# A change to a kernel

A Trainium2 kernel in raw Bass. Each change is traced through the code before it is run; then its result is given, and at the end why.

## The inputs

From the reference program:

~~~python
D_MODEL = 1024
BATCH = 1
SEQ = 256
DEPTH = 2
MEM_LEN = 256
EPS = 1e-6
N_EVEN = (DEPTH + 1) // 2
N_ODD = DEPTH // 2
MLSTM_HEADS = 4
MLSTM_DQK = 64
MLSTM_DV = 128
MLSTM_CHUNK = 64
GATE_SOFTCAP = 15.0
SB_HEADS = 4
SB_DH = 128
SB_BLOCK = 128
GDN_HEADS = 8
GDN_DK = 128
GDN_DV = 128
GDN_CONV = 4
GDN_CHUNK = 64
XA_HEADS = 4
XA_DH = D_MODEL // XA_HEADS
D_FF = 4 * D_MODEL
ML_QK = MLSTM_HEADS * MLSTM_DQK
ML_V = MLSTM_HEADS * MLSTM_DV
SB_W = SB_HEADS * SB_DH
AB_SIZES = (ML_QK, ML_QK, ML_V, ML_V, MLSTM_HEADS, MLSTM_HEADS, SB_W, SB_W, SB_W)
AB_IN = sum(AB_SIZES)
AB_OUT = ML_V + SB_W
GDN_QK = GDN_HEADS * GDN_DK
GDN_VW = GDN_HEADS * GDN_DV
GDN_CONV_CH = 2 * GDN_QK + GDN_VW
C_SIZES = (GDN_CONV_CH, GDN_VW, GDN_HEADS, GDN_HEADS)
C_IN = sum(C_SIZES)
HEAD_DIM = 64
ROPE_DIM = HEAD_DIM // 4
ROPE_THETA = 500000.0
N_FOX_HEADS = 8
N_DSA_HEADS = 8
N_MOBA_HEADS = D_MODEL // HEAD_DIM
DSA_KV_RANK = 128
DSA_NOPE_DIM = HEAD_DIM - ROPE_DIM
DSA_V_DIM = HEAD_DIM
def setup_inputs(seed=0):
    out = dict(first_inputs(seed))
    for name, value in second_inputs(seed + 1).items():
        if name != "x":
            out[name + "_2"] = value
    return out
def setup_inputs(seed=0):
    import zlib
    import numpy as np
    out = dict(_drawn_inputs(seed))
    spreads = {}
    factors = {'ab_b_i': 8.0,
     'ab_head_gain': 5.139,
     'c_head_gain': 6.787,
     'xa_norm': 8.0,
     'mem_norm': 8.0,
     'attn_norm_2': 5.035,
     'ffn_norm_2': 4.976,
     'final_norm_2': 2.839,
     'g_ckv_2': 8.0,
     'conv_b_2': 8.0}
    for name, (base, spread) in spreads.items():
        noise = np.random.default_rng([zlib.crc32(name.encode()), seed]).standard_normal(out[name].shape)
        drawn = base * np.exp(spread * noise) if base else spread * noise
        out[name] = jnp.asarray(drawn.astype(out[name].dtype))
    for name, factor in factors.items():
        out[name] = (out[name] * factor).astype(out[name].dtype)
    return out
~~~

## The kernel

This version passes the check below. Parts that the changes do not touch are left out, as marked.

~~~python
from contextlib import ExitStack
import numpy as np
import concourse.bass as bass
from concourse import mybir
F32 = mybir.dt.float32
F32R = mybir.dt.float32r
I32 = mybir.dt.int32
ACT = mybir.ActivationFunctionType
ALU = mybir.AluOpType
AX = mybir.AxisListType.X
P = 128
T = 256
TT = T // P
D = 1024
C = D // P
EPS = 1e-6
# ... lines 17 to 22 left out
BANKS = 4
ML_H, SB_H, GD_H, XA_H, FOX_H, DSA_H, IDX_H, MOBA_H = 4, 4, 8, 4, 8, 8, 4, 16
FF = 4096
FF2 = 2816
FF2_C = FF2 // P
TOPK = 64
# ... lines 29 to 52 left out
    at = 0
# ... lines 54 to 63 left out
    at = 0
# ... lines 65 to 73 left out
class Counts:
    def __init__(self, eng, sems):
        self.eng, self.sems, self.seen = eng, sems, {}
    def expect(self, name, n=1):
        self.seen[name] = self.seen.get(name, 0) + n
        return self.seen[name]
    def more(self, name, n=1):
        self.eng.wait_ge(self.sems(name), self.expect(name, n))
def build_program(nc, panels, consts_in, smalls_in, x_in, mem_in, pos_in, out):
    with ExitStack() as ctx:
        def sb(name, shape, dt=F32):
            return ctx.enter_context(nc.sbuf_tensor(name, shape, dt))
        sems = {}
        def sem(name):
            if name not in sems:
                sems[name] = ctx.enter_context(nc.semaphore(name))
            return sems[name]
        def sb_over(name, over, shape, dt, over_dt):
            with nc.sbuf_tensor(over, shape, over_dt) as other:
                pass
            return sb(name, shape, dt), other
        ring_hi = sb("ring_hi", [P, RING, PANEL * P], F32R)
        ring, ring_lo = sb_over("ring", "ring_lo", [P, RING, PANEL * P], F32, F32R)
        consts = sb("consts", [P, N_CONST])
        smalls = sb("smalls", [P, N_SMALL])
        xT = sb("xT", [P, C, T])
        x_hi = sb("x_hi", [P, C, T], F32R)
        x_lo = sb("x_lo", [P, C, T], F32R)
        memn = sb("memn", [P, C, T])
        sq = sb("sq", [P, C, T])
        scratch, mix_hi = sb_over("scratch", "mix_hi", [P, C, T], F32, F32R)
        mixT, mix_lo = sb_over("mixT", "mix_lo", [P, C, T], F32, F32R)
        WORK = 17208
        work, work_r = sb_over("work", "work_parts", [P, WORK], F32, F32R)
        rstd = sb("rstd", [P, 2, 2 * T])
# ... lines 109 to 114 stand in the diff
        def const(name, rows=P):
            at, n = CONSTS[name]
            return consts[0:rows, at:at + n]
        def small(name, rows=P):
            at, n = SMALLS[name]
            return smalls[0:rows, at:at + n]
        ident, tri, rot = const("ident"), const("tri"), const("rot")
        ones = const("ones")[:, 0:P]
        eps = const("eps")
# ... lines 124 to 132 left out
        def pair(ap):
            return ap.rearrange("p (a b) -> p a b", b=T)
# ... lines 135 to 177 left out
        ev = area(0, 17, T)
        EV_IQ, EV_IK, EV_KR, EV_CKV, EV_DQ, EV_FQ, EV_FK = 0, 2, 3, 4, 5, 9, 13
        fv, dv = (area(4352 + 1040 * i, 2 * 8, 65) for i in range(2))
        dk = area(6432, 4, T)
# ... lines 182 to 188 left out
        iw = area(13056, 2, 4)
        top8 = area(13064, 2, 8)
        rope_tmp = sq[:, 2:4, :]
        mo_q, mo_k, mo_v = area(0, 8, T), area(2048, 8, T), area(4096, 2 * 16, 65)
        mo_diag, mo_norm = area(6176, P), area(6176 + P, TT)
# ... lines 194 to 210 left out
        def _(sp):
            first = CONSTS["ident"][0]
            sp.dma_start(xT[:, :, :], x_in).then_inc(sem("stream_here"), 16)
# ... lines 214 to 220 left out
            sp.dma_start(memn[:, :, :], mem_in).then_inc(sem("memory_here"), 16)
# ... lines 222 to 229 left out
            sp.wait_ge(sem("renewed"), 2 * C)
            sp.dma_start(out, xT[:, :, :]).then_inc(sem("stored"), 16)
            sp.wait_ge(sem("stored"), 16)
        @block.gpsimd
        def _(pool):
# ... lines 235 to 248 left out
        norm_banks = []
        @block.tensor
        def _(pe):
            told = Counts(pe, sem)
            state = {"head": 0, "block": 0, "used": 0, "act": 0, "dve": 0}
            owner = {"act": [], "dve": []}
            def bank(who, freed_by):
                n = state[who]
                state[who] += 1
                if freed_by == "norm_used":
                    norm_banks.append(n)
                if n >= BANKS:
                    name, value = owner[who][n - BANKS]
                    pe.wait_ge(sem(name), value)
                owner[who].append((freed_by, told.expect(freed_by)))
                return (ps_act if who == "act" else ps_dve)[:, n % BANKS, :]
            def mm(o, lhsT, rhs, start, stop, full=None):
                ins = pe.matmul(o, lhsT, rhs, start=start, stop=stop, skip_group_check=True)
                mark(ins, full)
# ... lines 268 to 278 left out
            def project(who, freed_by, src, k_chunks, m_tiles, need=None, skip=(), then=None, after=None):
                for m0 in range(0, m_tiles, 2):
                    o = bank(who, freed_by)
                    for m in range(m0, m0 + 2):
                        half, k = o[:, (m - m0) * T:(m - m0 + 1) * T], 0
                        while k < k_chunks:
                            n, b0 = divmod(state["block"], PANEL)
                            s, blocks = n % RING, min(PANEL - b0, k_chunks - k)
                            state["block"] += blocks
                            if m in skip:
                                pe.wait_ge(sem("lo_made"), 2 * n + 2)
                                state["used"] += 1
                                k += blocks
                                continue
                            arriving = need and m == 0
                            if b0 == 0 and not arriving:
                                pe.wait_ge(sem("hi_made"), n + 1)
                            for i in range(2):
                                for b in range(b0, b0 + blocks):
                                    kk, cols = k + b - b0, slice(b * P, (b + 1) * P)
                                    last = kk == k_chunks - 1
                                    if i == 0:
                                        if arriving:
                                            need(kk)
                                            low_ready(n, b)
                                        mm(half, ring_hi[:, s, cols], src[0][:, kk, :], kk == 0, False)
                                        mm(half, ring_hi[:, s, cols], src[1][:, kk, :], False, False)
                                    if i == 1 and not arriving:
                                        low_ready(n, b)
                                    if i == (0 if arriving else 1):
                                        state["used"] += b == PANEL - 1
                                        full = last and (m == m0 + 1 or m + 1 in skip)
                                        mm(half, ring_lo[:, s, cols], src[0][:, kk, :], False, last,
                                           who if full else None)
                            k += blocks
                    if then and m0 == 0:
                        then()
                    if after:
                        after(m0 // 2)
# ... lines 318 to 337 left out
            def narrow(o, w, src, lo, hi, who=None):
                for k in range(C):
                    mm(o, w[:, k, lo:hi], src[:, k, :], k == 0, k == C - 1, who if k == C - 1 else None)
            def norm_sums(added=0):
                o = bank("act", "norm_used")
                chunks = ([0, 1] if added else []) + list(range(2 * added, C))
                for k in chunks:
                    if k == 0 and added:
                        told.more("squares_added")
                    elif k % 2 == 0:
                        told.more("squared")
                    mm(o[:, 0:T], ones, sq[:, k, :], k == 0, k == chunks[-1], "act" if k == chunks[-1] else None)
            def pairs_of(name):
                def need(k):
                    if k % 2 == 0:
                        told.more(name)
                return need
            x_parts, mix_parts = (x_hi, x_lo), (mix_hi, mix_lo)
# ... lines 356 to 371 left out
                        pe.wait_ge(sem("act_out"), at[h])
# ... lines 373 to 381 left out
            def attend(name, pairs, keys, values, bias=None):
                at = {}
                feats = told.seen.get("mix_lo", 0)
                for s in range(pairs + 4):
# ... lines 386 to 406 left out
                        pe.wait_ge(sem("act_out"), at[p])
# ... lines 408 to 415 left out
                    if s >= 4:
                        p = s - 4
                        pe.wait_ge(sem("head_scaled"), told.seen["head_scaled"] - min(1, pairs + 3 - s))
# ... lines 419 to 423 left out
            def out_project_chunks(feats):
                project("dve", "resid", mix_parts, C, 8, need=lambda k: pe.wait_ge(sem("mix_lo"), feats + k + 1))
# ... lines 426 to 428 left out
            def xa():
                project("dve", "xa_q", x_parts, C, 8, need=pairs_of("stream_parts"),
                        then=lambda: norm_sums(added=4))
                pe.wait_ge(sem("xa_q"), told.seen["xa_q"])
# ... lines 433 to 442 left out
            def mlp(l):
                hidden_from[f"w1_{l}"] = state["dve"] % BANKS
                project("dve", "hidden", x_parts, C, FF // P, need=pairs_of("stream_parts"),
                        then=lambda: norm_sums(added=4))
                at = told.seen["hidden"] - FF // P // 2
                project("dve", "resid", (h_hi, h_lo), FF // P, C,
                        need=lambda k: pe.wait_ge(sem("hidden"), at + k // 2 + 1) if k % 2 == 0 else None)
            def ffn(l):
                hidden_from[f"up{l}"] = state["dve"] % BANKS
                project("dve", "ff_hidden", x_parts, C, 2 * FF2_C, need=pairs_of("stream_parts"),
                        then=lambda: norm_sums(added=4))
                at = told.seen["ff_hidden"] - FF2_C
                project("dve", "resid", (f_hi, f_lo), FF2_C, C,
                        need=lambda k: pe.wait_ge(sem("ff_hidden"), at + k + 1))
# ... lines 457 to 507 left out
            pe.wait_ge(sem("act_out"), sb_at)
# ... lines 509 to 520 left out
            pe.wait_ge(sem("act_out"), told.seen["act_out"])
# ... lines 522 to 538 left out
            project("dve", "resid", mix_parts, C, 8,
                    need=lambda k: told.more("mix_parts", 3 if k == 0 else 1) if k in (0, 2) else None)
# ... lines 541 to 573 left out
            for half in range(2):
# ... lines 575 to 626 left out
                pe.wait_ge(sem("t_ready"), told.seen["t_ready"])
                at = {}
                for hh in range(HALF):
# ... lines 630 to 632 left out
                    at[hh] = told.seen["act_out"]
                for hh in range(HALF):
                    pe.wait_ge(sem("act_out"), at[hh])
                    o = bank("act", "act_out")
                    mm(o[:, 0:P], gd_kd[:, 2 * hh, :], gd_y[:, 2 * hh, :], True, True, "act")
                    at[hh] = told.seen["act_out"]
                for hh in range(HALF):
                    pe.wait_ge(sem("act_out"), at[hh])
# ... lines 641 to 643 left out
                    at[hh] = told.seen["act_out"]
                for hh in range(HALF):
                    h = half * HALF + hh
                    pe.wait_ge(sem("act_out"), at[hh])
# ... lines 648 to 651 left out
            def delta_norms(i):
                for g in {1: (0, 1), 2: (2, 3)}.get(i, ()):
                    pe.wait_ge(sem("osq"), osq_at + 2 * g + 2)
                    mm(bank("act", "norm_used"), ones, sq[:, 2 * g:2 * g + 2, :], True, True, "act")
            osq_at = told.seen["osq"] - GD_H
            memory_side(delta_norms)
# ... lines 658 to 681 stand in the diff
            pe.wait_ge(sem("roped"), told.seen["roped"])
            for t in range(TT):
                for i in range(2):
                    o = bank("act", "idx_relu")
                    r = slice(64 * i, 64 * i + 64)
                    for g in range(2):
                        mm(o[:, g * T:(g + 1) * T], ev[r, EV_IQ + g, t * P:(t + 1) * P], ev[r, EV_IK, :], True,
                           True, "act" if g else None)
            told.more("ckv")
            w_uk, w_uv = small("w_uk_2"), small("w_uv_2")
            for g0 in range(0, 4, 2):
                o = bank("dve", "dsa_keys")
                for j in range(2):
                    mm(o[:, j * T:(j + 1) * T], w_uk[:, (g0 + j) * P:(g0 + j + 1) * P], ckv_n, True, True,
# ... lines 696 to 703 stand in the diff
            told.more("gate_rows")
            def fox_bias(h, o):
                mm(o, sel_r[:, h * P:(h + 1) * P], spread_rows(rows_r), True, False)
            told.more("values_ones", 2)
            told.more("sel_ready")
            feats = attend("fox", FOX_H // 2,
                           lambda p, r: (ev[r, EV_FQ + p, :], ev[r, EV_FK + p, :]),
                           lambda h: [fv[:, k * 8 + h, :] for k in range(2)], bias=fox_bias)
            pe.wait_ge(sem("roped"), told.seen["roped"])
            pe.wait_ge(sem("dsa_keys"), told.seen["dsa_keys"])
            attend("dsa", DSA_H // 2,
                   lambda p, r: (ev[r, EV_DQ + p, :], dk[r, p, :]),
# ... lines 716 to 718 left out
            project("dve", "moba_qk", x_parts, C, 16, need=pairs_of("stream_parts"),
                    then=lambda: norm_sums(added=4))
            for n in range(8):
                rotate((mo_q if n < 4 else mo_k)[:, 2 * (n % 4):2 * (n % 4) + 2, :], n + 1, "moba_qk")
                if n % 2:
                    project_tokens("act", "act_out", x_parts, 1)
            pe.wait_ge(sem("roped"), told.seen["roped"])
            pe.wait_ge(sem("act_out"), told.seen["act_out"])
# ... lines 727 to 733 left out
        def _(act):
            told = Counts(act, sem)
            state = {"n": 0, "norm": 0, "split": 0}
            said, last = {}, []
            def tell(ins, name):
                said[name] = said.get(name, 0) + 1
                ins.then_inc(sem(name), 1)
                last[:] = [name]
            def settle():
                if last:
                    act.wait_ge(sem(last[0]), said[last[0]])
            def step(ins):
                tell(ins, "act_step")
                settle()
            def reach(stage, i=0):
                while state["split"] <= min(FIRST[stage] + i + LEAD, N_PANELS - 1):
                    n = state["split"]
                    state["split"] += 1
                    act.wait_ge(panel_here[n % RING], 16 * (n // RING + 1))
                    tell(act.activation(ring_hi[:, n % RING, :], ring[:, n % RING, :], ACT.Copy), "hi_made")
            def take():
                n = state["n"]
                state["n"] += 1
                settle()
                act.wait_ge(sem("act_full"), n + 1)
                return ps_act[:, n % BANKS, :]
            def copy_out(dst, scale=1.0, name="act_out", cols=2 * T, func=ACT.Copy):
                src = take()[:, 0:cols]
# ... lines 762 to 773 stand in the diff
                log_exp()
                o = take()
                r = rstd[0:rows, state["norm"] % 2, 0:cols]
                state["norm"] += 1
                step(act.activation(r, o[0:rows, 0:cols], ACT.Ln, bias=eps[0:rows, :], scale=mean))
                tell(act.activation(r, r, ACT.Exp, scale=-0.5), "rstd")
            def softmax_heads(heads, drain):
                for s in range(heads + 3):
                    if s < heads:
                        told.more("smax")
                        for t in range(2):
                            ins = act.activation(probs_sb[s % 3][:, t, :], scores_sb[s % 3][:, t, :], ACT.Exp,
                                                 bias=negmax[s % 3][:, t:t + 1], accum_out=rowsum[s % 3][:, t:t + 1])
                        tell(ins, "sexp")
                    if 2 <= s < heads + 2:
                        copy_out(probs_t[(s - 2) % 2], cols=2 * T)
                    if s >= 3:
                        drain(s - 3)
            def attend(pairs, chunk):
                for s in range(pairs + 4):
                    if s < pairs:
                        told.more("pair_max")
                        b = pair_scores[s % 3]
                        for n in range(4):
                            cols = P if n % 2 == 0 else T
                            ins = act.activation(b[:, n, 0:cols], b[:, n, 0:cols], ACT.Exp,
                                                 bias=pair_max[s % 3][:, 4 + n:5 + n])
                        tell(ins, "pair_exp")
                    if 2 <= s < pairs + 2:
                        for i in range(2):
# ... lines 804 to 811 stand in the diff
                step(act.activation(dst, dst, ACT.Exp, scale=-1.0))
                return act.activation(dst, dst, ACT.Ln, bias=1.0)
            def memory_side(l, start, stop):
                for p in range(start, stop):
                    reach(f"xk{l}", 2 * p + 1)
                    copy_out(xk[:, 2 * p:2 * p + 2, :], name="mem_keys")
                if stop == 4:
                    if l:
                        told.more("mixed", 2)
                    for p in range(4):
                        reach(f"xv{l}", 2 * p + 1)
                        copy_out(xv[:, :, p * T:(p + 1) * T], name="mem_values")
            def xa(l):
                reach(f"xq{l}", 1)
                rsqrt(T, 1.0 / D)
                reach(f"xo{l}")
                softmax_heads(XA_H, lambda h: copy_out(mixT[:, 2 * h:2 * h + 2, :], name="mix_out"))
                squares(f"xo{l}", C, 4)
            def hidden_bank():
                n = state["hidden"]
                state["hidden"] += 1
                return ps_dve[:, n % BANKS, :]
            def mlp(l):
                state["hidden"] = hidden_from[f"w1_{l}"]
                reach(f"w1_{l}", 1)
                rsqrt(T, 1.0 / D)
                for m in range(0, FF // P, 2):
                    reach(f"w1_{l}", m + 1)
                    o = hidden_bank()
                    told.more("relu")
# ... lines 842 to 848 stand in the diff
                rsqrt(T, 1.0 / D)
                for m in range(FF2_C):
                    reach(f"up{l}", 2 * m + 1)
# ... lines 852 to 855 left out
                    tell(act.activation(f_hi[:, m, :], u, ACT.Copy), "ff_hi")
                squares(f"down{l}", FF2_C, 3 if l else 4)
            log_exp()
            act.wait_ge(sem("stream_here"), 16)
            for c in range(0, C, 2):
                tell(act.activation(sq[:, c:c + 2, :], xT[:, c:c + 2, :], ACT.Square), "squared")
            reach("ab_in", -1)
            rsqrt(T, 1.0 / D)
            told.more("angles")
            act.activation(sinT[:, :], angle[:, 0, :], ACT.Sin)
            tell(act.activation(cosT[:, :], angle[:, 1, :], ACT.Sin), "tables")
# ... lines 867 to 869 left out
            for p, (dst, scale) in enumerate(drains):
                reach("ab_in", 2 * p + 1)
                copy_out(dst, scale=scale)
            reach("ab_in", 13)
# ... lines 874 to 883 left out
            drains = [(ml_q, {}), (ml_k, {"scale": 64 ** -0.5})]
            drains += [(ml_v[:, :, p * T:(p + 1) * T], {}) for p in range(2)]
            drains += [(ml_gate[:, 2 * p:2 * p + 2, :], {}) for p in range(2)]
            for s in range(SB_H + 2):
# ... lines 888 to 900 left out
                if s <= SB_H:
                    reach("ab_in", 15 + 2 * s)
                    copy_out(drains[s + 1][0], **drains[s + 1][1])
# ... lines 904 to 907 left out
            for h in range(ML_H):
                told.more("ml_d")
                for j in range(2):
                    ins = act.activation(ml_w[h % 2][:, j, :], ml_d[h % 2][:, j, :], ACT.Exp,
                                         bias=ab_cols[:, 4 * j + h:4 * j + h + 1])
# ... lines 913 to 958 left out
            for half in range(2):
                for s in range(HALF + 1):
                    if s < HALF:
                        h = half * HALF + s
                        told.more("gb")
                        for c in range(2):
                            act.activation(gd_dec[h % 2][:, c, :], gd_dec[h % 2][:, c, :], ACT.Exp,
                                           bias=gd_cols[:, 4 + c, h:h + 1])
                        act.activation(gd_eg[h % 2], gd_gb[h % 2][:, 0, P:T], ACT.Exp)
                        settle()
                        tell(act.activation(gd_kc[h % 2], gd_cols[:, 0, h:h + 1], ACT.Exp, scale=-1.0,
                                       bias=gd_gb[h % 2][:, 0, P - 1:P]), "decays")
# ... lines 971 to 980 left out
                for k in range(1, LEVELS):
                    for g in range(2):
                        y = gd_y[:, 4 * g:4 * g + 4, :]
                        act.activation(even(y, k), dense(take(), k), ACT.Copy)
                        tell(act.activation(odd(y, k), dense(const("ones"), k), ACT.Copy, scale=0.0), "y_ready")
# ... lines 986 to 988 left out
                log_exp()
                for hh in range(HALF):
                    o = take()
                    act.activation(gd_y[:, 2 * hh, :], o[:, 0:P], ACT.Copy)
                    tell(act.activation(gd_y[:, 2 * hh + 1, :], o[:, P:2 * P], ACT.Copy, scale=-1.0), "act_out")
                for j in range(2):
                    for hh in range(HALF):
                        copy_out(gd_b[:, 2 * hh + j, :], cols=P)
                for hh in range(HALF):
                    h = half * HALF + hh
                    o = take()
                    act.activation(qkv4[:, 2, h, :], o[:, 0:T], ACT.Copy)
                    tell(act.activation(sq[:, h, :], o[:, 0:T], ACT.Square), "osq")
            memory_side(1, 0, 2)
            for g in range(4):
# ... lines 1004 to 1006 left out
                    told.more("mixed")
                rsqrt(2 * T, 1.0 / P)
            memory_side(1, 3, 4)
# ... lines 1010 to 1033 stand in the diff
                copy_out(ev[:, EV_DQ + 2 * p:EV_DQ + 2 * p + 2, :], scale=0.125)
            reach("even_in", 10)
            for i in range(4):
                if i >= 2:
                    told.more("idx_used")
# ... lines 1039 to 1053 stand in the diff
            attend(DSA_H // 2, 4)
            squares("even_out", C, 4)
            ffn(0)
            reach("odd_in", 1)
            rsqrt(T, 1.0 / D)
            told.more("norm_columns", TT)
            for p in range(4):
                reach("odd_in", 2 * p + 17)
                o = pair(take())
# ... lines 1063 to 1069 stand in the diff
            squares("odd_out", C, 4)
            ffn(1)
            rsqrt(T, 1.0 / D)
        @block.vector
        def _(dve):
            told = Counts(dve, sem)
            state = {"n": 0, "norm": 0}
            said, last = {}, []
            def tell(ins, name):
                said[name] = said.get(name, 0) + 1
                ins.then_inc(sem(name), 1)
                last[:] = [name]
            def settle():
                if last:
                    dve.wait_ge(sem(last[0]), said[last[0]])
            def step(ins):
                tell(ins, "dve_step")
                settle()
            def take():
                n = state["n"]
                state["n"] += 1
                settle()
                dve.wait_ge(sem("dve_full"), n + 1)
                return ps_dve[:, n % BANKS, :]
            def factors(cols, mean=1.0 / D, rows=P, keep=None):
                n = norm_banks[state["norm"]]
                f = rstd[0:rows, state["norm"] % 2, 0:cols]
                m = ps_act[0:rows, n % BANKS, 0:cols]
                state["norm"] += 1
                settle()
                told.more("rstd")
                step(dve.scalar_tensor_tensor(m, m, EPS / mean, f, ALU.add, ALU.mult))
                step(dve.scalar_tensor_tensor(m, m, -0.5 * mean, f, ALU.mult, ALU.mult))
                keep = f if keep is None else keep
                tell(dve.scalar_tensor_tensor(keep, m, 1.5, f, ALU.add, ALU.mult), "norm_used")
                settle()
# ... lines 1106 to 1111 stand in the diff
                for c in range(C):
                    tell(dve.scalar_tensor_tensor(x[:, c, :], x[:, c, :], gain[:, c:c + 1], f, ALU.mult, ALU.mult),
                         name)
            def in_parts(hi, lo, x, cs, name):
                settle()
                step(dve.tensor_copy(hi[:, cs, :], x[:, cs, :]))
                tell(dve.tensor_tensor(lo[:, cs, :], x[:, cs, :], plain(hi[:, cs, :]), ALU.subtract), name)
            def norm(gain, x_free=None):
                f = factors(T)
                def whole(c0):
                    for c in range(c0, c0 + 2):
                        ins = dve.scalar_tensor_tensor(sq[:, c, :], xT[:, c, :], gain[:, c:c + 1], f, ALU.mult,
                                                       ALU.mult)
                    tell(ins, "dve_step")
                if x_free:
                    for c in range(0, C, 2):
                        whole(c)
                    told.more(*x_free)
                for c in range(0, C, 2):
                    if not x_free:
                        whole(c)
                    in_parts(x_hi, x_lo, sq, slice(c, c + 2), "normed")
            def residual(gain=None, add=0):
# ... lines 1135 to 1196 left out
            def softmax_heads(heads, mask):
                for s in range(heads + 1):
# ... lines 1199 to 1206 left out
                    if s:
                        h = s - 1
                        told.more("sexp")
                        step(dve.reciprocal(rowsum[h % 3][:, 2:4], rowsum[h % 3][:, 0:2]))
                        for t in range(2):
# ... lines 1212 to 1221 stand in the diff
            xa_gain, mlp_gain, ffn_gain = small("xa_norm"), small("mlp_norm"), small("ffn_norm_2")
            zero = const("zero")
            def xa(l):
                first = take()
                f = spread(factors(T), 2)
                for p in range(4):
                    o = pair(take() if p else first)
                    tell(dve.scalar_tensor_tensor(xq[:, 2 * p:2 * p + 2, :], o, (D // XA_H) ** -0.5, f, ALU.mult,
                                                  ALU.mult), "xa_q")
                softmax_heads(XA_H, pair(zero.broadcast_to((P, TT * T))))
                mix_parts([1, 1, 1, 1])
                residual(mlp_gain[:, l * C:(l + 1) * C], add=4)
            def mlp(l, gain=None):
                f = spread(factors(T), 2)
                assert state["n"] % BANKS == hidden_from[f"w1_{l}"]
                for m in range(0, FF // P, 2):
                    o = pair(take())
                    tell(dve.scalar_tensor_tensor(o, o, 0.0, f, ALU.max, ALU.mult), "relu")
                    cs = slice(m, m + 2)
                    told.more("hidden_hi")
                    tell(dve.tensor_tensor(h_lo[:, cs, :], o, plain(h_hi[:, cs, :]), ALU.subtract), "hidden")
                residual(gain, 4 if gain is not None else 3)
            def ffn(l, gain, add):
                f = spread(factors(T), 2)
                w = small("conv_w_2").rearrange("p (l m j) -> p l m j", l=2, j=3)[:, l]
                bias = small("conv_b_2")[:, l * FF2_C:(l + 1) * FF2_C]
# ... lines 1248 to 1285 left out
            norm(small("mix_norm")[:, 0:C])
# ... lines 1287 to 1289 left out
            dve.tensor_scalar(r(3), o[0:ML_H, 0:T], small("ab_b_i", ML_H), None, ALU.add)
            tell(dve.tensor_scalar(r(4), o[0:ML_H, T:2 * T], small("ab_b_f", ML_H), None, ALU.add), "gate_sums")
            told.more("gate_logs")
            one = const("ones", 8)
# ... lines 1294 to 1297 left out
            tell(dve.scalar_tensor_tensor(r(6), r(4), -1.0, r(1), ALU.mult, ALU.subtract), "gate_scans")
            def gained(name, n, gain):
                w = small(name).rearrange("p (k c) -> p k c", c=n)
                for k in range(C):
# ... lines 1302 to 1307 stand in the diff
                if s == 2:
                    memory_f = factors(T)
                if s < SB_H:
# ... lines 1311 to 1314 left out
                if s:
                    z = sb_z[(s - 1) % 2]
                    o = pair(take())
                    step(dve.tensor_tensor(z, z, o, ALU.subtract))
                    tell(dve.tensor_tensor(z, z, strict, ALU.add), "sb_arg")
            renorm(memn, small("mem_norm"), "memory_normed", memory_f)
            tell(dve.tensor_copy(ab_cols[:, 0:8], take()[:, 0:8]), "cols")
            causal_t = causal_mask("causal_t")
            def ml_rows(h):
                o = take()
                dve.scalar_tensor_tensor(ml_d[h % 2], spread(o[:, 0:T], 2), -1.0, causal_t, ALU.mult, ALU.add)
# ... lines 1326 to 1419 left out
            for half in range(2):
# ... lines 1421 to 1438 left out
                def cut(k, g):
                    settle()
                    tell(dve.tensor_tensor(gd_b[:, 4 * g:4 * g + 4, :], gd_at[:, 4 * g:4 * g + 4, :],
                                      spread(levels[:, k, :], 4), ALU.mult), "b_ready")
# ... lines 1443 to 1446 left out
                for g in range(2):
# ... lines 1448 to 1450 left out
                    dve.tensor_tensor(gd_tt[:, gs, :], spread(ident, 4), gd_b[:, gs, :], ALU.subtract)
                    tell(dve.tensor_tensor(gd_t[:, gs, :], spread(ident, 4), o, ALU.subtract), "t_ready")
# ... lines 1453 to 1461 left out
            told.more("gate_silu", 4)
            mix_heads(0)
            mix_heads(1)
# ... lines 1465 to 1477 stand in the diff
            step(dve.tensor_scalar(r(0), r(3), -1.0, None, ALU.mult))
            step(dve.memset(plain(rows_r), 0.0))
            step(dve.tensor_copy(rows_r[0:8, :], r(0)))
# ... lines 1481 to 1488 stand in the diff
            for i in range(4):
                told.more("idx_relu")
                t, first = divmod(i, 2)
                for ii in range(2):
                    ih = first + 2 * ii
                    rr = idx_r[i % 2][:, ii, :]
                    if ih == 0:
                        ins = dve.tensor_scalar(idx_acc[:, t, :], rr, iw[:, t, 0:1], None, ALU.mult)
                    else:
                        ins = dve.scalar_tensor_tensor(idx_acc[:, t, :], rr, iw[:, t, ih:ih + 1], idx_acc[:, t, :],
                                                       ALU.mult, ALU.add)
# ... lines 1500 to 1529 stand in the diff
                                              ALU.mult), "moba_qk")
            for n in range(8):
                rope((mo_q if n < 4 else mo_k)[:, 2 * (n % 4):2 * (n % 4) + 2, :])
            tell(dve.memset(mo_v[:, :, 64:65], 1.0), "values_ones")
# ... lines 1534 to 1536 left out
            renorm(xT, small("final_norm_2"), "renewed")
# ... lines 1538 to 1545 left out
def weight_stream(i):
    wi, e = i["ab_w_in"][0], i["w_in_even_2"][0]
    at = np.cumsum([0, 256, 256, 512, 512, 4, 4, 512, 512, 512])
    mq, mk, mv, mo, _, _, sq_, sk, sv = (wi[:, at[n]:at[n + 1]] for n in range(9))
    at = np.cumsum([0, 512, 512, 512, 8, 512, 128, 16, 256, 64, 4])
    fq, fk, fv, _, dq, ckv, kr, iq, ik, _ = (e[:, at[n]:at[n + 1]] for n in range(10))
    pad = np.zeros((D, 48), e.dtype)
# ... lines 1553 to 1572 left out
def small_operands(i):
    s = np.zeros((P, N_SMALL), i["x"].dtype)
    def put(name, a):
        at, n = SMALLS[name]
# ... lines 1577 to 1587 left out
    narrow = {"w_if": w[:, 1536:1544], "w_ba": i["c_w_in"][0][:, 4096:4112],
# ... lines 1589 to 1599 left out
        at, n = CONSTS[name]
# ... lines 1601 to 1652 left out
~~~

## The check

Each version is built for the chip and then run in the instruction-level simulator with its race detector on. The run must end, and the outputs must be finite and agree with the reference within bounds. A version can fail by a data race, a semaphore race, a deadlock, NaN or inf, wrong values, a read of memory that it has not written, or a refusal by the build. The simulator fills memory that was never written with NaN and refuses most reads of bytes that still belong to an earlier tile.

## Change 1, to the kernel above

~~~diff
--- before.py
+++ after.py
@@ -109,6 +109,8 @@
         cosT = sb("cosT", [P, T])
         sinT = sb("sinT", [P, T])
         stream_f = sb("stream_f", [P, T])
+        norm_col = sb("norm_col", [P, TT])
+        both_gain = sb("both_gain", [P, C])
         ps_act = ctx.enter_context(nc.psum_tensor("ps_act", [P, BANKS, 2 * T], F32))
         ps_dve = ctx.enter_context(nc.psum_tensor("ps_dve", [P, BANKS, 2 * T], F32))
         panel_here = [sem(f"panel_here{i}") for i in range(RING)]
@@ -658,24 +660,30 @@
             out_project()
             xa()
             mlp(1)
-            norm_sums(added=3)
-            norm_sums()
-            def gates_even():
+            def norms_and_gates_even():
+                o = bank("act", "norm_used")
+                told.more("squares_added")
+                for k in range(2):
+                    mm(o[:, 0:T], ones, sq[:, k, :], k == 0, k == 1)
+                for k in range(C):
+                    if k % 2 == 0:
+                        told.more("gained_squares")
+                    mm(o[:, T:2 * T], ones, memn[:, k, :], k == 0, k == C - 1, "act" if k == C - 1 else None)
+                told.more("w_fi_gained")
                 o = bank("dve", "gate_sums")
                 w_fi = small("w_fi").rearrange("p (k c) -> p k c", k=C)
-                narrow(o[0:FOX_H, 0:T], w_fi, sq, 0, 8)
+                narrow(o[0:FOX_H, 0:T], w_fi, xT, 0, 8)
                 for t in range(TT):
                     for k in range(C):
-                        mm(o[:, T + 4 * t:T + 4 * t + 4], sq[:, k, t * P:(t + 1) * P], w_fi[:, k, 8:12], k == 0,
+                        mm(o[:, T + 4 * t:T + 4 * t + 4], xT[:, k, t * P:(t + 1) * P], w_fi[:, k, 8:12], k == 0,
                            k == C - 1, "dve" if t and k == C - 1 else None)
-            project("act", "act_out", x_parts, C, 4, need=pairs_of("normed"), then=gates_even)
+            project("act", "act_out", x_parts, C, 4, need=pairs_of("stream_parts"), then=norms_and_gates_even)
             rope_from = told.seen["act_out"]
-            project("act", "act_out", x_parts, C, 2, skip=(1,))
-            ckv_at = told.seen["act_out"]
+            project("dve", "ckv_raw", x_parts, C, 2, skip=(1,))
             told.more("tables")
             rotate(ev[:, 0:2, :], rope_from)
             rotate(ev[:, 2:4, :], rope_from)
-            pe.wait_ge(sem("act_out"), ckv_at)
+            told.more("squared")
             mm(bank("act", "norm_used")[:, 0:T], ones, sq[:, 0, :], True, True, "act")
             project("act", "act_out", x_parts, C, 4)
             dq_at = told.seen["act_out"]
@@ -696,8 +704,9 @@
                        "dve" if j else None)
             for k in range(2):
                 mm(bank("act", "act_out"), ckv_n[:, k * P:(k + 1) * P], w_uv, True, True, "act")
-            project("act", "act_out", x_parts, C, 8)
+            project("dve", "fox_qk", x_parts, C, 8)
             project_tokens("act", "act_out", x_parts, 2)
+            pe.wait_ge(sem("fox_qk"), told.seen["fox_qk"])
             rotate(ev[:, EV_DQ:EV_DQ + 2, :], dq_at)
             rotate(ev[:, EV_DQ + 2:EV_DQ + 4, :], dq_at)
             pe.wait_ge(sem("act_out"), told.seen["act_out"])
@@ -762,12 +771,16 @@
                 if len(dst.shape) == 3:
                     src = src.rearrange("p (a b) -> p a b", b=dst.shape[2])
                 tell(act.activation(dst, src, func, scale=scale), name)
-            def squares(stage, k, added=0):
+            def squares(stage, k, added=0, gain=None):
                 for c in range(0, C, 2):
                     reach(stage, -(-(c + 2) * k // PANEL) - 1)
                     told.more("resid")
                     tell(act.activation(sq[:, c:c + 2, :], xT[:, c:c + 2, :], ACT.Square),
                          "to_add" if c < 2 * added else "squared")
+                    for i in (c, c + 1) if gain is not None else ():
+                        ins = act.activation(memn[:, i, :], xT[:, i, :], ACT.Square, scale=gain[:, i:i + 1])
+                    if gain is not None:
+                        tell(ins, "gained_squares")
             def log_exp():
                 act.preload_act_table_set("natural_log_exp_and_others")
             def rsqrt(cols, mean, rows=P):
@@ -804,8 +817,6 @@
                             copy_out(pair_pt[(s - 2) % 2][:, i, :], cols=T + P)
                     if s >= 4:
                         tell(act.activation(mix_hi[:, chunk + s - 4, :], take()[:, 0:T], ACT.Copy), "mix_hi")
-            def values_out(dst):
-                tell(act.activation(dst, take().rearrange("p (t h d) -> p t h d", t=2, d=64), ACT.Copy), "act_out")
             def logs(dst, src):
                 log_exp()
                 step(act.activation(dst, src, ACT.Abs))
@@ -842,7 +853,7 @@
                     settle()
                     step(act.activation(o, o, ACT.Square))
                     tell(act.activation(h_hi[:, m:m + 2, :], pair(o), ACT.Copy), "hidden_hi")
-                squares(f"w2_{l}", FF // P, 3 if l else 4)
+                squares(f"w2_{l}", FF // P, 4, small("final_norm") if l else None)
             def ffn(l):
                 state["hidden"] = hidden_from[f"up{l}"]
                 reach(f"up{l}", 1)
@@ -1010,24 +1021,25 @@
             squares("c_out", C, 4)
             xa(1)
             mlp(1)
-            reach("even_in")
-            rsqrt(T, 1.0 / D)
-            for c in range(0, C, 2):
-                told.more("renewed", 2)
-                tell(act.activation(sq[:, c:c + 2, :], xT[:, c:c + 2, :], ACT.Square), "squared")
-            rsqrt(T, 1.0 / D)
+            reach("even_in", 1)
+            copy_out(ev[:, 0:2, :])
+            log_exp()
+            o = take()
+            both = rstd[:, state["norm"] % 2, :]
+            state["norm"] += 1
+            told.more("norms_joined")
+            act.activation(both[:, 0:T], o[:, 0:T], ACT.Ln, bias=eps, scale=1.0 / D)
+            step(act.activation(both[:, T:2 * T], o[:, T:2 * T], ACT.Ln, scale=1.0 / D))
+            tell(act.activation(both, both, ACT.Exp, scale=-0.5), "rstd")
             r = lambda i: ev_rows[0:FOX_H, i, :]
             reach("even_in", 2)
             told.more("gate_sums")
             tell(logs(r(2), r(1)), "gate_logs")
-            reach("even_in", 1)
-            copy_out(ev[:, 0:2, :])
             reach("even_in", 3)
             copy_out(ev[:, 2:4, :])
             reach("even_in", 5)
-            o = take()
-            act.activation(sq[:, 0, :], o[:, 0:T], ACT.Square)
-            tell(act.activation(ev[:, EV_CKV, :], o[:, 0:T], ACT.Copy), "act_out")
+            told.more("ckv_raw")
+            tell(act.activation(sq[:, 0, :], ev[:, EV_CKV, :], ACT.Square), "squared")
             rsqrt(T, 1.0 / P)
             for p in range(2):
                 reach("even_in", 2 * p + 7)
@@ -1039,15 +1051,16 @@
                 copy_out(idx_r[i % 2], name="idx_relu", func=ACT.Relu)
             for k in range(2):
                 copy_out(dv[:, 8 * k:8 * k + 8, 0:64])
-            for p in range(2):
-                reach("even_in", 2 * p + 11)
-                copy_out(ev[:, EV_FQ + 2 * p:EV_FQ + 2 * p + 2, :], scale=0.125)
-            for p in range(2):
-                reach("even_in", 2 * p + 15)
-                copy_out(ev[:, EV_FK + 2 * p:EV_FK + 2 * p + 2, :])
+            reach("even_in", 17)
+            told.more("norm_columns", TT)
             for p in range(2):
                 reach("even_in", 2 * p + 19)
-                values_out(fv[:, :, 0:64].rearrange("p (t h) d -> p t h d", t=2)[:, :, 4 * p:4 * p + 4, :])
+                o = pair(take())
+                for t in range(TT):
+                    ins = act.activation(fv[:, 8 * t + 4 * p:8 * t + 4 * p + 4, 0:64],
+                                         o[:, t, :].rearrange("p (h d) -> p h d", d=64), ACT.Copy,
+                                         scale=norm_col[:, t:t + 1])
+                tell(ins, "act_out")
             tell(act.activation(sel_r, const("sel"), ACT.Copy), "sel_ready")
             reach("even_out")
             attend(FOX_H // 2, 0)
@@ -1063,7 +1076,7 @@
                 for t in range(TT):
                     ins = act.activation(mo_v[:, 16 * t + 4 * p:16 * t + 4 * p + 4, 0:64],
                                          o[:, t, :].rearrange("p (h d) -> p h d", d=64), ACT.Copy,
-                                         scale=mo_norm[:, t:t + 1])
+                                         scale=norm_col[:, t:t + 1])
                 tell(ins, "act_out")
             reach("odd_out")
             attend(MOBA_H // 2, 0)
@@ -1106,6 +1119,11 @@
                 return keep
             def spread(ap, n):
                 return ap.rearrange("p (a b) -> p a b", a=1).broadcast_to((ap.shape[0], n, ap.shape[1]))
+            def norm_columns(f, diag):
+                for t in range(TT):
+                    tell(dve.tensor_tensor_reduce(diag, f[:, t * P:(t + 1) * P], ident, 1.0, 0.0, ALU.mult, ALU.add,
+                                                  norm_col[:, t:t + 1]), "norm_columns")
+                    settle()
             def renorm(x, gain, name, f=None):
                 if f is None:
                     f = factors(T)
@@ -1212,10 +1230,10 @@
                             ins = dve.tensor_scalar(probs_sb[h % 3][:, t, :], probs_sb[h % 3][:, t, :],
                                                     rowsum[h % 3][:, 2 + t:3 + t], None, ALU.mult)
                         tell(ins, "pnorm")
-            def rope(raw):
+            def rope(raw, cos=cosT[:, :], sin=sinT[:, :]):
                 o = pair(take())
-                dve.tensor_tensor(rope_tmp, o, spread(sinT[:, :], 2), ALU.mult)
-                step(dve.tensor_tensor(raw, raw, spread(cosT[:, :], 2), ALU.mult))
+                dve.tensor_tensor(rope_tmp, o, spread(sin, 2), ALU.mult)
+                step(dve.tensor_tensor(raw, raw, spread(cos, 2), ALU.mult))
                 tell(dve.tensor_tensor(raw, raw, rope_tmp, ALU.add), "roped")
             def causal_mask(name):
                 return pair(const(name))
@@ -1302,6 +1320,8 @@
                     ins = dve.tensor_scalar(w[:, k, :], w[:, k, :], gain[:, k:k + 1], None, ALU.mult)
                 tell(ins, name + "_gained")
             gained("w_ba", 16, small("mix_norm")[:, C:2 * C])
+            step(dve.tensor_tensor(both_gain[:, :], small("final_norm"), small("attn_norm_2")[:, 0:C], ALU.mult))
+            gained("w_fi", 12, both_gain[:, :])
             dve.wait_ge(sem("consts_here"), 16)
             strict, strict01 = causal_mask("strict_t"), causal_mask("strict01_t")
             for s in range(SB_H + 1):
@@ -1465,13 +1485,32 @@
             mix_parts([0, 0, 0, 0])
             residual(xa_gain[:, C:2 * C], add=4)
             xa(1)
-            mlp(1)
-            renorm(xT, small("final_norm"), "renewed")
-            norm(small("attn_norm_2")[:, 0:C])
+            mlp(1, both_gain[:, :])
+            n = norm_banks[state["norm"]]
+            F, both = stream_f[:, :], rstd[:, state["norm"] % 2, :]
+            state["norm"] += 1
+            m = ps_act[:, n % BANKS, :]
+            settle()
+            dve.wait_ge(sem("act_full"), n + 1)
+            step(dve.tensor_scalar(F, m[:, 0:T], EPS * D, None, ALU.add))
+            tell(dve.scalar_tensor_tensor(m[:, T:2 * T], F, EPS, m[:, T:2 * T], ALU.mult, ALU.add), "norms_joined")
+            told.more("rstd")
+            dve.scalar_tensor_tensor(m[:, 0:T], m[:, 0:T], EPS * D, both[:, 0:T], ALU.add, ALU.mult)
+            step(dve.tensor_tensor(m[:, T:2 * T], m[:, T:2 * T], both[:, T:2 * T], ALU.mult))
+            step(dve.scalar_tensor_tensor(m, m, -0.5 / D, both, ALU.mult, ALU.mult))
+            step(dve.scalar_tensor_tensor(F, m[:, T:2 * T], 1.5, both[:, T:2 * T], ALU.add, ALU.mult))
+            tell(dve.scalar_tensor_tensor(both[:, 0:T], m[:, 0:T], 1.5, both[:, 0:T], ALU.add, ALU.mult), "norm_used")
+            norm_columns(F, memn[:, 0, 0:P])
             r = lambda i: ev_rows[0:FOX_H, i, :]
             o = take()
-            dve.tensor_copy(iw, o[:, T:T + 8].rearrange("p (a b) -> p a b", b=4))
-            tell(dve.tensor_scalar(r(1), o[0:FOX_H, 0:T], small("b_fox_f_2", FOX_H), None, ALU.add), "gate_sums")
+            for t in range(TT):
+                dve.tensor_scalar(iw[:, t, :], o[:, T + 4 * t:T + 4 * t + 4], norm_col[:, t:t + 1], None, ALU.mult)
+            step(dve.tensor_tensor(r(1), o[0:FOX_H, 0:T], F[0:FOX_H, :], ALU.mult))
+            tell(dve.tensor_scalar(r(1), r(1), small("b_fox_f_2", FOX_H), None, ALU.add), "gate_sums")
+            cos_f, sin_f = sq[:, 4, :], sq[:, 5, :]
+            dve.tensor_tensor(cos_f, cosT[:, :], F, ALU.mult)
+            step(dve.tensor_tensor(sin_f, sinT[:, :], F, ALU.mult))
+            tell(dve.tensor_tensor(ev[:, EV_CKV, :], take()[:, 0:T], F, ALU.mult), "ckv_raw")
             told.more("gate_logs")
             step(log_sigmoid(r(1), r(2)))
             step(dve.tensor_tensor_scan(r(3), one, r(2), 0.0, ALU.mult, ALU.add))
@@ -1481,8 +1520,9 @@
             tell(dve.tensor_tensor(rows_r[32:40, :], r(0), plain(rows_r[0:8, :]), ALU.subtract), "gate_rows")
             for v in (fv, dv):
                 tell(dve.memset(v[:, :, 64:65], 1.0), "values_ones")
-            rope(ev[:, 0:2, :])
-            rope(ev[:, 2:4, :])
+            rope(ev[:, 0:2, :], cos_f, sin_f)
+            rope(ev[:, 2:4, :], cos_f, sin_f)
+            renorm(xT, small("final_norm"), "renewed", both[:, 0:T])
             f = factors(T, 1.0 / P)
             tell(dve.scalar_tensor_tensor(ckv_n, ev[:, EV_CKV, :], small("g_ckv_2"), f, ALU.mult, ALU.mult), "ckv")
             causal = causal_mask("causal")
@@ -1500,30 +1540,30 @@
                     step(ins)
                 dve.sem_inc(sem("idx_used"), 1)
             step(dve.scalar_tensor_tensor(idx_acc, idx_acc, 0.0625, causal, ALU.mult, ALU.add))
-            for _ in range(TOPK // 8):
+            for g in range(2):
+                tell(dve.tensor_tensor(dk[:, 2 * g:2 * g + 2, :], pair(take()), spread(ev[:, EV_KR, :], 2), ALU.add),
+                     "dsa_keys")
+            for i in range(TOPK // 8):
                 for t in range(TT):
                     ins = dve.max(top8[:, t, :], idx_acc[:, t, :])
                 step(ins)
                 for t in range(TT):
                     ins = dve.match_replace(idx_acc[:, t, :], top8[:, t, :], idx_acc[:, t, :], -3e38)
                 step(ins)
+                if i % 2:
+                    at = (EV_FQ if i < 4 else EV_FK) + 2 * (i // 2 % 2)
+                    tell(dve.scalar_tensor_tensor(ev[:, at:at + 2, :], pair(take()), 0.125 if i < 4 else 1.0,
+                                                  spread(F, 2), ALU.mult, ALU.mult), "fox_qk")
             step(dve.tensor_scalar(dsa_mask, idx_acc, -2e38, -BIG, ALU.is_gt, ALU.mult))
             step(dve.tensor_tensor(dsa_mask, dsa_mask, causal, ALU.add))
-            for g in range(2):
-                tell(dve.tensor_tensor(dk[:, 2 * g:2 * g + 2, :], pair(take()), spread(ev[:, EV_KR, :], 2), ALU.add),
-                     "dsa_keys")
-            rope(ev[:, EV_DQ:EV_DQ + 2, :])
-            rope(ev[:, EV_DQ + 2:EV_DQ + 4, :])
+            rope(ev[:, EV_DQ:EV_DQ + 2, :], cos_f, sin_f)
+            rope(ev[:, EV_DQ + 2:EV_DQ + 4, :], cos_f, sin_f)
             attend("fox", FOX_H // 2, causal, 0)
             attend("dsa", DSA_H // 2, dsa_mask, 4)
             residual(ffn_gain[:, 0:C], add=4)
             ffn(0, small("attn_norm_2")[:, C:2 * C], 4)
             f = factors(T)
-            for t in range(TT):
-                ins = dve.tensor_tensor_reduce(mo_diag, f[:, t * P:(t + 1) * P], ident, 1.0, 0.0, ALU.mult,
-                                               ALU.add, mo_norm[:, t:t + 1])
-                tell(ins, "norm_columns")
-                settle()
+            norm_columns(f, mo_diag)
             for n in range(8):
                 raw = (mo_q if n < 4 else mo_k)[:, 2 * (n % 4):2 * (n % 4) + 2, :]
                 tell(dve.scalar_tensor_tensor(raw, pair(take()), 0.125 if n < 4 else 1.0, spread(f, 2), ALU.mult,
~~~

### Trace

1. The hunks in order, without judgement.
- SBUF: `norm_col` [P,2] and `both_gain` [P,8].
- PE: the two norm sums become one bank with two groups (`sq` 0..1 and all `memn` chunks). Gates read `xT`. The projection waits on `stream_parts`. ckv moves to a "dve" bank, and a `squared` wait precedes its norm.
- PE: the four fox q/k banks move to "dve", with a wait on `fox_qk`.
- ACT: `squares` gains a `gain` and writes `memn`; `values_out` goes; mlp(1) adds all four square pairs.
- ACT: the joined rsqrt, the ckv square from `ev`, scaled fox values, and `norm_col` in moba.
- DVE: `norm_columns`, `rope` with chosen tables, w_fi gained, the joined factors, F-scaled gates, ckv, fox q/k, and earlier `dk`.

2. Is the algebra right? Let S = sum x² and G = sum (g1 x)². The DVE sets F = S + EPS·D, then m2 = EPS·F + G. ACT takes Ln(m2/D) and Exp(-0.5·), which is 1/sqrt(G/D + EPS(S/D + EPS)). Two successive norms give r1 = 1/sqrt(S/D+EPS), then 1/sqrt(r1²G/D+EPS), and their product is the same expression. The refinement forms m·f, then -0.5/D·m·f, then (m+1.5)·f for both halves. The first half has EPS·D added beforehand, matching the bias `eps` in ACT's Ln. The values agree.

3. Is each F-free operand scaled exactly once? The parts carry `both_gain`, through `mlp(1, both_gain[:, :])`. IQ, IK, KR and DQ get F through `cos_f` and `sin_f` on both rope terms. ckv gets F in its `tensor_tensor`, and fox q/k by `spread(F, 2)`. The fox values get `norm_col[:, t:t+1]` per token. The gates use raw `xT`, gained w_fi, and F or norm_col, with the bias added afterwards. All once.

4. Do the "act" banks match ACT's takes? With base n, PE issues ev0 (n), norms (n+1, from `then` at m0 == 0), ev2 (n+2), ckv norm (n+3), dq (n+4, n+5), idx ×4, dv ×2, values ×2. ACT takes `ev[:, 0:2]`, `o = take()`, `ev[:, 2:4]`, rsqrt, dq ×2, idx ×4, dv ×2, fv ×2. They are equal. Bank n+5 reuses n+1 and waits on `norm_used`, which the DVE tells after its last write there.

5. Do the "dve" banks match? PE issues gates, ckv, rope, rope, keys ×2, fox ×4, rope ×2. The DVE takes gates, ckv, rope ×2, keys ×2 before the TOPK loop, then one at i=1,3,5,7. At i=1 `at` = 9, at i=3 it is 11, at i=5 13, at i=7 15, so chunks 9..16 are covered, with 0.125 for the first two. The last ropes follow. Twelve on each side.

6. Can PE's new waits deadlock? fox 1 and 2 need the first ropes freed; fox 3 and 4 need both keys. Keys follow the idx loop, whose ACT copies precede `reach("even_in", 17)`. That reach splits panels one at a time, each telling `hi_made`, while PE consumes them with the DVE freeing its banks. At `fox_qk`, the DVE needs only its own loop and four filled banks. RING and LEAD are left out; the advance within a reach is incremental, so no cycle shows.

7. Is the joined norm circular? ACT copies ev0, takes the norm bank, and waits for `norms_joined`. The DVE tells that after `wait_ge(sem("act_full"), n + 1)`, where n is the norm's own "act" index, so it needs no ACT step. The DVE then waits for `rstd`, which ACT tells next. ACT then waits for `gate_sums`, whose PE part needs only `w_fi_gained` and panels already split for tile 0..1. The chain closes.

8. Does anything collide in that PSUM bank? PE finishes both groups before the marked last matmul; the first is complete when the second one's start clears bits, so data stays. The DVE reads and writes before `norms_joined`; ACT reads between it and `rstd`; the DVE writes afterwards. PE is kept off by `norm_used`. The engines alternate.

9. Who writes `memn` and who reads it? ACT squares `xT` into it after each `resid`, and tells `gained_squares` four times; PE waits four times. `norm_columns(F, memn[:, 0, 0:P])` overwrites chunk 0 after `act_full` n+1, hence after PE's last read. The older readers belong to the memory projections, whose PE work precedes xa(1) and mlp(1). The square's scale is a [P,1] pointer, which the Trainium skill's ScalarE page allows, computing func(scale·in).

10. Do square counts hold? With `squares(..., 4, ...)` every pair tells `to_add`, and `residual(gain, 4)` consumes four, so none of mlp(1)'s squares counts as `squared`. The next `squared` is ACT's `sq[:, 0, :]` from `ev`, matching PE's single `told.more("squared")`. `norm_columns` reaches 2 and later 4, as ACT expects both times. `renewed` is still told 8 + 8 for SP's `2 * C`.

11. Is `xT` overwritten early? `renorm(xT, ..., both[:, 0:T])` follows the gates' `take()` and both rope takes, so PE has read `xT`. ACT's reads precede `gained_squares`, already passed through PE. `both` lies in one `rstd` slot; the ckv rsqrt writes the other.

12. Are same-engine Vector dependences held? The Trainium skill's Vector page says a read-after-write needs a semaphore. F is stepped before norm_columns; each column is settled; `both_gain` is stepped before `gained`; `sin_f` is stepped, covering `cos_f` on the in-order queue; `r(1)` is stepped before the bias add. fox_qk's tell at i=1, 3 and 5 is followed by `dve.max` on unrelated bytes, then a step; the one at i=7 is followed by the stepped write of `dsa_mask`.

13. Do the moved buffers stay intact? `cos_f` and `sin_f` are sq 4 and 5; rope_tmp is sq 2..3 and the ckv square is sq 0. No printed line writes 4 or 5 before the last ropes. `dk` (6432 to 7456) is now written before the top-k; the placement of `idx_acc` is in left-out lines 182 to 188, so no overlap can be shown. The `ev` chunks lie over the hidden area, whose PE reads end before any even_in bank is full.

14. Operands: `iw` comes from PSUM with a [P,1] scalar; every Vector op here has at most one PSUM tensor input, since `both`, F and `ev` are in SBUF. `m` in and out with `both` is legal. The growth is 40 bytes of data per partition, and the total cannot be formed.

15. Weighing: no count, order or value fault appears in printed lines. The riskiest new access is the Vector engine's direct work on the joined norm bank, closed by `dve.wait_ge(sem("act_full"), n + 1)` with `norms_joined` and `rstd`. Remaining doubt lies in the unseen areas around `dk` and sq 4..5. The forecast is that this version passes.

Verdict before the run: it passes the check (chance of passing: 82 in 100).

### Result

The version passed the check.

## Why change 1 passed

A near version produced NaN or inf:

~~~text
NonfiniteError: dt.float32@ps_act_set+1024:[[2048, 128], [1, 256]]_acted has 16379 nan elements, 49.9847412109375%
~~~

From that version to this one:

~~~diff
--- before.py
+++ after.py
@@ -1023,10 +1023,11 @@
             mlp(1)
             reach("even_in", 1)
+            copy_out(ev[:, 0:2, :])
             log_exp()
             o = take()
             both = rstd[:, state["norm"] % 2, :]
             state["norm"] += 1
+            told.more("norms_joined")
             act.activation(both[:, 0:T], o[:, 0:T], ACT.Ln, bias=eps, scale=1.0 / D)
-            told.more("norms_joined")
             step(act.activation(both[:, T:2 * T], o[:, T:2 * T], ACT.Ln, scale=1.0 / D))
             tell(act.activation(both, both, ACT.Exp, scale=-0.5), "rstd")
@@ -1035,6 +1036,4 @@
             told.more("gate_sums")
             tell(logs(r(2), r(1)), "gate_logs")
-            reach("even_in", 1)
-            copy_out(ev[:, 0:2, :])
             reach("even_in", 3)
             copy_out(ev[:, 2:4, :])
~~~

The joined norm is the easiest place to break, because `take()` selects a bank only by count: `return ps_act[:, n % BANKS, :]`. PE's `project` calls `bank(who, freed_by)` for the first pair before `then()` runs `norms_and_gates_even`. The first q/k tile is therefore "act" bank n and the norm sums are bank n+1. ACT must drain in that order, and `copy_out(ev[:, 0:2, :])` now stands before `o = take()`.

The near version took the norm first, so its `o` was the raw projection tile. `ACT.Ln` of signed values gives NaN about half the time. The message reports 16379 of 128 × 256 = 32768 elements, which is 49.98%. Its offset, read as elements, likely names the first half of bank 2, so the first `Ln` likely failed. The rule comes from the code's own counters, and the message bears it out.

The near version also had `told.more("norms_joined")` after the first `Ln`. With the order right, that wait keeps ACT's read of the norm bank apart from DVE's accesses to it before `norms_joined`. The Trainium skill's PSUM page counts even two engines' reads of one bank and quadrant as a collision. That placement alone was not run.

The trace in hindsight. Step 4 decided it: it numbers ev0 as n and the norms as n+1 and matches ACT's takes, which is exactly what the near version broke. Steps 7 and 8 cover the `norms_joined` handshake. Step 6 rested on unseen RING and LEAD, and step 13 on the left-out placement of `idx_acc`. The pass settles both for the simulator: no deadlock, and no overlap with `dk` that spoiled values. Nothing here was run on a chip.

To carry over. When a producer callback such as `then` inserts a bank between projection tiles, number the producer's banks and the consumer's `take()` calls in order. Also check that the cross-engine wait precedes the first read of a bank that both engines use.
